# A change to a kernel

A Trainium2 kernel in raw Bass. Each change is traced through the code before it is run; then its result is given, and at the end why.

## The inputs

From the reference program:

~~~python
D_MODEL = 1024
BATCH = 1
SEQ = 256
DEPTH = 2
F32 = jnp.float32
RMS_EPS = 1e-6
NEG = -1e30
N_ATTN_HEADS = 8
ATTN_HEAD_DIM = 64
ATTN_WIDTH = N_ATTN_HEADS * ATTN_HEAD_DIM
REL_BUCKETS = 32
REL_MAX_DIST = 1024
SSD_HEADS = 24
SSD_HEAD_DIM = 64
SSD_INNER = SSD_HEADS * SSD_HEAD_DIM
SSD_GROUPS = 4
SSD_STATE = 128
SSD_CONV = 4
SSD_CHUNK = 128
SSD_XBC = SSD_INNER + 2 * SSD_GROUPS * SSD_STATE
SWA_KV_HEADS = 2
SWA_WINDOW = 128
SWA_BLOCK = 128
GDN_HEADS = 12
GDN_HEAD_DIM = 128
GDN_INNER = GDN_HEADS * GDN_HEAD_DIM
GDN_CONV = 4
GDN_CHUNK = 64
MOBA_BLOCK = 256
MOBA_TOPK = 3
MOBA_QBLOCK = 128
FFN_DIM = 2816
FFN_CONV = 3
MIX_WIDTH = SSD_INNER + ATTN_WIDTH
AB_SIZES = (SSD_INNER, SSD_XBC, SSD_HEADS, ATTN_WIDTH, SWA_KV_HEADS * ATTN_HEAD_DIM, SWA_KV_HEADS * ATTN_HEAD_DIM)
AB_COLS = sum(AB_SIZES)
AB_SPLITS = tuple(int(v) for v in np.cumsum(AB_SIZES)[:-1])
CD_COLS = sum(CD_SIZES)
CD_SPLITS = tuple(int(v) for v in np.cumsum(CD_SIZES)[:-1])
~~~

The reference program's inputs, by name, type and shape:

~~~text
x: float32 [1, 256, 1024]
c: float32 [1, 1024]
rel_bias: float32 [32, 8]
norm_w: float32 [2, 4, 1024]
ada_w: float32 [2, 1024, 6144]
ada_b: float32 [2, 6144]
ab_w_in: float32 [1, 1024, 4888]
ab_w_out: float32 [1, 2048, 1024]
ssd_conv_w: float32 [1, 4, 2560]
ssd_conv_b: float32 [1, 2560]
ssd_dt_bias: float32 [1, 24]
ssd_a_log: float32 [1, 24]
ssd_d: float32 [1, 24]
ssd_norm_w: float32 [1, 1536]
swa_sinks: float32 [1, 8]
cd_w_in: float32 [1, 1024, 7704]
cd_w_out: float32 [1, 2048, 1024]
gdn_conv_w: float32 [1, 4, 4608]
gdn_dt_bias: float32 [1, 12]
gdn_a_log: float32 [1, 12]
gdn_norm_w: float32 [1, 128]
ffn_w_up: float32 [2, 1024, 5632]
ffn_conv_w: float32 [2, 3, 5632]
ffn_conv_b: float32 [2, 5632]
ffn_w_down: float32 [2, 2816, 1024]
~~~

## The kernel

This version passes the check below. Parts that the changes do not touch are left out, as marked.

~~~python
from contextlib import ExitStack
import numpy as np
import concourse.bass as bass
from concourse import mybir
F32 = mybir.dt.float32
F32R = mybir.dt.float32r
ACT = mybir.ActivationFunctionType
ALU = mybir.AluOpType
AX = mybir.AxisListType
ds = bass.ds
P = 128
D_MODEL, SEQ = 1024, 256
DT = D_MODEL // P
NB = SEQ // P
AH, AD = 8, 64
SSD_H, SSD_P, SSD_G = 24, 64, 4
HPG = SSD_H // SSD_G
GH, GD, GC = 12, 128, 64
# ... lines 19 to 21 left out
XBC_T, ZT, GQ_T, MIX_T = 20, 12, 36, 16
# ... lines 23 to 30 left out
PARTS, UNITS = layout()
# ... lines 32 to 42 left out
ROW = {"dt_bias0": 0, "a_log0": 24, "d": 48, "sinks": 72, "dt_bias1": 80, "a_log1": 92}
ROW_COLS = 104
# ... lines 45 to 83 left out
def build(nc, w_dram, ada_dram, x_dram, prm_dram, row_dram, cst_dram, bucket_dram, rel_dram, scratch, out_dram):
    with ExitStack() as ctx:
        sem = lambda name: ctx.enter_context(nc.semaphore(name))
        cursor = [-(-nc.sbuf_base // 32) * 32]
        def sb(name, shape, dt=F32, at=None):
            size = int(np.prod(shape[1:])) * 4
            off = cursor[0] if at is None else at
            t = nc.alloc_sbuf_tensor_at(name, [P] + list(shape[1:]), dt, offset=off)
            if at is None:
                cursor[0] += -(-size // 32) * 32
            return t
# ... lines 95 to 98 left out
        KB = 1024
        x = sb("x", [P, DT, SEQ])
        h_hi = sb("h_hi", [P, DT, SEQ], F32R)
        h_lo = sb("h_lo", [P, DT, SEQ], F32R)
# ... lines 103 to 107 left out
        rows = sb("rows", [P, ROW_COLS])
# ... lines 109 to 115 left out
        arena = region(78 * KB)
# ... lines 117 to 120 left out
        ada_long = sb("ada_long", [P, 8, 8, P], at=arena + 30 * KB)
        ada_out1 = sb("ada_out1", [P, 6, 8, P], at=arena + 12 * KB)
        ada_sum = sb("ada_sum", [P, 2, 2, P], at=extra + 10 * KB)
        assert cursor[0] <= nc.sbuf_usable_end, (cursor[0], nc.sbuf_usable_end)
        conv0 = sb("conv0", [P, XBC_T, SEQ], at=arena)
        conv1 = sb("conv1", [P, GQ_T, SEQ], at=arena)
        convs = (conv0, conv1)
        zs = sb("zs", [P, ZT, SEQ], at=arena + 36 * KB)
        sq = sb("sq", [P, DT, SEQ], at=arena)
        yr = sb("yr", [P, DT, SEQ], at=arena + 8 * KB)
        yg = sb("yg", [P, 2, SEQ], at=arena + 24 * KB)
        yv = sb("yv", [P, 2, SEQ], at=arena + 26 * KB)
        prod = sb("prod", [P, 2, SEQ], at=arena + 28 * KB)
        prm_rows = sb("prm_rows", [P, PRM_G, P], at=arena + 20 * KB)
# ... lines 135 to 140 stand in the diff
        att_k = sb("att_k", [P, 4, SEQ], at=at_lo + 4 * KB)
        att_v = sb("att_v", [P, NB, 512], at=at_lo + 8 * KB)
        bias = sb("bias", [P, AH, SEQ], at=arena + 48 * KB)
        hankels = (sb("hankel0", [P, AH, SEQ], at=arena + 20 * KB), sb("hankel1", [P, AH, SEQ], at=at_hi))
        xs_tok = sb("xs_tok", [P, NB, 1536], at=arena + 20 * KB)
        b_tok = sb("b_tok", [P, SSD_G, P], at=arena + 32 * KB)
        cb = sb("cb", [P, NB, SSD_G, P], at=arena + 48 * KB)
        h_in = sb("h_in", [P, 1536], at=arena + 52 * KB)
        xd = sb("xd", [P, 1536], at=arena + 58 * KB)
        lmat = sb("lmat", [P, 2, 4, P], at=arena + 64 * KB)
        mmat = sb("mmat", [P, 2, 4, P], at=arena + 68 * KB)
        cexp = sb("cexp", [P, 2, 4, P], at=arena + 72 * KB)
# ... lines 153 to 175 left out
        PB = [ctx.enter_context(nc.psum_tensor(f"proj{i}", [P, 512], F32)) for i in range(4)]
        AB = [ctx.enter_context(nc.psum_tensor(f"acc{i}", [P, 512], F32)) for i in range(4)]
        BANKS = PB + AB
        ada_ps = AB[3]
        def C(name, a=0, n=None, p0=0, p1=P):
            n = n or 128
            return cst[p0:p1, CST[name] + a:CST[name] + a + n]
# ... lines 183 to 185 left out
        in_landed = [sem(f"in_landed{i}") for i in range(5)]
        bias_vec_stored, hankel_landed, out_stored = sem("bias_vec_stored"), sem("hankel_landed"), sem("out_stored")
        w_landed = [sem(f"w_landed{i}") for i in range(4)]
        ada_landed = [sem(f"ada_landed{i}") for i in range(8)]
        w_rounded, w_split, w_used = sem("w_rounded"), sem("w_split"), sem("w_used")
        ada_terms, ada_added, mods_read = sem("ada_terms"), sem("ada_added"), sem("mods_read")
        act_step, dve_step = sem("act_step"), sem("dve_step")
        rel_ones, prm_turned, prm_ready, c_ready = (sem(n) for n in ("rel_ones", "prm_turned", "prm_ready", "c_ready"))
        vec_mm, vec_copied, hankel_mm, bias_ready = (sem(n) for n in ("vec_mm", "vec_copied", "hankel_mm", "bias_ready"))
        squares, sums, roots, scaled, h_rounded, h_ready, x_ready = (
            sem(n) for n in ("squares", "sums", "roots", "scaled", "h_rounded", "h_ready", "x_ready"))
        inv_rms, spread, y_scaled = sem("inv_rms"), sem("spread"), sem("y_scaled")
# ... lines 198 to 203 stand in the diff
        s_turned, s_copied, s_out, s_rounded, s_ready = (
            sem(n) for n in ("s_turned", "s_copied", "s_out", "s_rounded", "s_ready"))
        gate_abs, gate_exp, gate_ln, gate_ready = (sem(n) for n in ("gate_abs", "gate_exp", "gate_ln", "gate_ready"))
        d_item_mm, d_item, d_cum_mm, d_cum, d_tail, d_xd = (sem(n) for n in ("ssd_item_mm", "ssd_item", "ssd_cum_mm", "ssd_cum", "ssd_tail", "ssd_xd"))
        d_decay_mm, d_diff, d_decay, d_mmat, d_y_mm, d_y = (
            sem(n) for n in ("ssd_decay_mm", "ssd_diff", "ssd_decay", "ssd_mmat", "ssd_y_mm", "ssd_y"))
        d_gated, d_sq, d_sum, d_root, d_inv, d_spread, d_mix, d_rounded, mix_ready = (
            sem(n) for n in ("ssd_gated", "ssd_sq", "ssd_sum", "ssd_root", "ssd_inv", "ssd_spread", "ssd_mix", "ssd_rounded", "mix_ready"))
        n_sq, n_sum, n_root, n_inv, n_spread, n_unit = (
            sem(n) for n in ("l2_sq", "l2_sum", "l2_root", "l2_inv", "l2_spread", "l2_unit"))
        v_turned, v_copied, k_turned, k_copied = (sem(n) for n in ("v_turned", "v_copied", "k_turned", "k_copied"))
        g_cum_mm, g_cum, g_tail, g_tot = (sem(n) for n in ("gdn_cum_mm", "gdn_cum", "gdn_tail", "gdn_total"))
        g_decay_mm, g_diff, g_decay, g_gram_mm, g_gram = (
            sem(n) for n in ("gdn_decay_mm", "gdn_diff", "gdn_decay", "gdn_gram_mm", "gdn_gram"))
        i_off, i_y_mm, i_y, i_y_bd, i_z_mm, i_zt_mm, i_inv, i_bd = (
            sem(n) for n in ("inv_off", "inv_y_mm", "inv_y", "inv_y_bd", "inv_z_mm", "inv_zt_mm", "inv_done", "inv_bd"))
        g_scaled = sem("gdn_scaled")
        c_ks_mm, c_resid, c_tr_mm, c_vnew, c_o_mm, c_o, c_u_mm, c_state = (
            sem(n) for n in ("scan_ks_mm", "scan_resid", "scan_tr_mm", "scan_vnew", "scan_o_mm", "scan_o", "scan_u_mm", "scan_state"))
        o_sqd, o_root, o_scaled, o_turned, o_mixed, o_rounded = (
            sem(n) for n in ("o_sqd", "o_root", "o_scaled", "o_turned", "o_mixed", "o_rounded"))
        o_split = sem("o_split")
        freed = {}
# ... lines 227 to 240 left out
        banks = {n: BANKS[bank_id(n)] for n in freed}
        before = {n: max((m for m in freed if m < n and bank_id(m) == bank_id(n)), default=None) for n in freed}
# ... lines 243 to 255 left out
        def w_half(n, a):
            s = (2 * n + a) % 4
            return w_hi[:, s], w_lo[:, s], raw[:, n % 4, 4 * a:4 * a + 4]
# ... lines 259 to 265 left out
        def S(name, a=0, n=48, p0=0, p1=P):
            names.setdefault(name, len(names))
            assert len(names) <= 36
            return small[p0:p1, names[name], a:a + n]
        def bc(ap, *shape):
            return ap.broadcast_to(list(shape))
        def one(ap):
            return ap.rearrange("p (a t) -> p a t", a=1)
        last_copy = {q: freed[PARTS[q][0] + PARTS[q][1] - 1][1] for q in ("k0", "v0", "z0", "k1", "v1", "z1")}
        O_BANK = (AB[3], PB[2])
        Y_BANK = (AB[2], AB[3], PB[2])
        FIRST_AFTER = [PARTS[q][0] % 4 for q in ("dt0", "up0", "up0", "dt1", "dt1", "up1", "up1", "up1")]
        SUM_BANK = [PB[(f + 2) % 4] for f in FIRST_AFTER]
        ROW_BANK = [PB[(f + 1) % 4] for f in FIRST_AFTER]
        ADA_BANK = {"q0": PB[3], "k0": PB[3], "v0": PB[3], "out0": PB[2], "down0": PB[0], "q1": PB[3], "k1": PB[3], "v1": PB[3],
                    "out1": PB[1], "down1": PB[2]}
        ADA_AFTER = {("q0", 3): 16, ("k0", 0): 18, ("v0", 0): 20, ("down0", 3): 52, ("down0", 21): 70, ("q1", 3): 72,
                     ("k1", 1): 74, ("k1", 3): 76, ("v1", 1): 78, ("down1", 3): 92, ("down1", 21): 94}
        for k in range(5, 17, 2):
            ADA_AFTER["out0", k], ADA_AFTER["out1", k] = 40 + k - 5, 80 + k - 5
        def k_tail(name, k):
# ... lines 287 to 289 left out
            return k >= count if isinstance(k, int) else count <= 4
        V_BANK = (PB[0], PB[1])
        OUT_STEPS = [(g, b) for g in range(GH // 4) for b in range(NB)]
        SCAN = [(c, g) for c in range(SEQ // GC) for g in range(GH // 4)]
        block = ctx.enter_context(nc.Block())
        @block.sync
        def _(sp):
            def load_w(n, i=0):
                if n >= 4:
                    sp.wait_ge(w_split, 8 * i + 2 * n - 6)
# ... lines 300 to 309 left out
            def stream(n0, end):
                if end - n0 >= 4:
                    with sp.Fori(0, (end - n0) // 4) as i:
                        for j in range(4):
                            load_w(n0 + j, i)
                for n in range(n0 + (end - n0) // 4 * 4, end):
                    load_w(n)
# ... lines 317 to 319 left out
            sp.dma_start(prm_rows[:, :, :], prm_dram).then_inc(in_landed[0], 16)
            sp.dma_start(cst[:, :], cst_dram).then_inc(in_landed[1], 16)
            for m in range(4):
                load_ada(m)
            sp.dma_start(x[:, :, :], x_dram).then_inc(in_landed[2], 16)
            for m in range(4, 8):
                load_ada(m)
            sp.dma_start(rows[:, :], row_dram.broadcast_to([P, ROW_COLS])).then_inc(in_landed[3], 16)
            sp.dma_start(bucket[0:33, :, :], bucket_dram).then_inc(in_landed[4], 16)
            sp.dma_start(rel[0:32, :], rel_dram).then_inc(in_landed[4], 16)
# ... lines 330 to 406 left out
        def _(pe):
            def mm(out, a, b, start=True, stop=True):
                return pe.matmul(out, a, b, start=start, stop=stop, skip_group_check=True)
# ... lines 410 to 414 left out
            def ada_sums(m, i, bank, first=False):
                p = ada_pair(m)
                pe.wait_ge(ada_terms, 8 * p + 8 + 16 * i)
                if not isinstance(i, int):
                    pe.nop(nofuse=True)
                for q in range(2):
                    last = mm(bank[:, 0:P], ada_sum[:, p % 2, q], C("pick", P - 1 - m - q) if isinstance(i, int) else
                              cst[:, ds(CST["pick"] + P - 1 - m - q - 4 * i, P)], first and q == 0, True)
                last.then_inc(ada_added, 2)
            def ada_with(name, k, i, j):
                if isinstance(k, int) and (name, k) in ADA_AFTER:
                    m = ADA_AFTER[name, k]
# ... lines 427 to 435 stand in the diff
                        pe.wait_ge(s, 4 * per * i + at)
                    for a in range(2):
                        pe.wait_ge(w_split, 8 * i + 2 * n + a + 1)
# ... lines 439 to 455 stand in the diff
                else:
                    for k in some:
                        step(k, 0, k)
            def project_values(some):
                n0, cnt = PARTS["v1"]
                for k in some:
                    if k == 0:
                        for n in (n0, n0 + 1):
                            s, at, _ = freed[before[n]]
                            pe.wait_ge(s, at)
                    for a in range(2):
                        pe.wait_ge(w_split, 2 * (n0 + k) + a + 1)
                        hi, lo, _ = w_half(n0 + k, a)
# ... lines 469 to 473 left out
                        last.then_inc(w_used, 1)
                    ada_with("v1", k, 0, k)
            def accumulate(name, ready, first_ready, at):
                n0, cnt = PARTS[name]
                def step(k, i, j):
# ... lines 479 to 481 left out
                    for a in range(2):
                        pe.wait_ge(w_split, 8 * i + 2 * n + a + 1)
                        hi, lo, _ = w_half(n, a)
# ... lines 485 to 490 left out
                        last.then_inc(w_used, 1)
# ... lines 492 to 501 left out
            def keep_busy(event, count, width):
                n = PARTS[("dt0", "up0", "up0", "dt1", "dt1", "up1", "up1")[event]][0]
                s, at, _ = freed[before[n]] if before[n] is not None else (prm_ready, 1, 1)
# ... lines 505 to 507 left out
            def root_mean_square(event):
# ... lines 509 to 513 left out
                spread_rows(ROW_BANK[event], S("inv_rms", 0, 2)).then_inc(spread, 1)
            def bias_tiles(layer):
                pe.wait_ge(hankel_landed, 16 * (layer + 1))
                for q in range(4):
                    last = mm(AB[q][:, :], C("reverse"), hankels[layer][:, 2 * q:2 * q + 2, :])
                last.then_inc(hankel_mm, 1)
            def attention(layer):
# ... lines 521 to 525 left out
                pe.wait_ge(copied, last_copy[f"k{layer}"])
                for h in range(AH):
                    p0, t = AD * (h % 2), h // 2
                    q_, k_ = att_q[p0:p0 + AD, t], att_k[p0:p0 + AD, t if layer else h // 4]
                    if h >= 3:
# ... lines 531 to 536 stand in the diff
                        ada_unit(22 + 2 * m, PB[3])
                        ada_unit(23 + 2 * m, PB[3])
                        if m < 2:
                            project("z0", some=(m + 1,))
                else:
                    project_values((2, 3))
                    pe.wait_ge(s_biased, 32)
                    for m in range(6):
                        if m >= 4:
                            pe.wait_ge(v_copied, m - 3)
                        for q in range(4):
                            b, h = (4 * m + q) // GH, (4 * m + q) % GH
                            last = pe.transpose(AB[m % 4][:, q * P:q * P + P], conv1[:, 24 + h, b * P:b * P + P], C("ident"))
                        last.then_inc(v_turned, 1)
                    pe.wait_ge(v_copied, 6)
                pe.wait_ge(copied, last_copy[f"v{layer}"])
                def values(h):
# ... lines 554 to 561 left out
                    mm(o[:, P:2 * P], att_v[:, 1, c0:c0 + AD], pt[:, P:2 * P], False, True).then_inc(s_out, 1)
# ... lines 563 to 586 left out
            def ssd():
# ... lines 588 to 592 left out
                for m in range(7):
                    bank = item(m)
# ... lines 595 to 600 left out
                for b in range(NB):
                    bank = item(7 + b)
# ... lines 603 to 609 left out
                mm(PB[2][:, 48:72], C("ones"), S("da", 0, 24)).then_inc(d_cum_mm, 1)
# ... lines 611 to 613 left out
                for g in range(SSD_G):
                    mm(item(9 + g)[:, 0:384], b_tok[:, g], xd[:, 384 * g:384 * g + 384]).then_inc(d_item_mm, 1)
# ... lines 616 to 667 left out
            def gdn():
# ... lines 669 to 684 left out
                for m in range(3):
                    for w, rhs in ((0, 12), (1, 0)):
                        bank = 2 * m + w
                        if bank >= 4:
                            pe.wait_ge(g_gram, bank - 3)
# ... lines 690 to 699 left out
                for lv in range(LEVELS):
                    for m in range(3):
# ... lines 702 to 704 left out
                        stacks(BANKS[m], of, iv if lv else (lambda s: C("ident_chunk", 0, GC)), m).then_inc(i_y_mm, 1)
# ... lines 706 to 776 left out
            pe.wait_ge(in_landed[0], 16)
            pe.wait_ge(in_landed[1], 16)
            for g in range(PRM_G):
                last = pe.transpose(PB[g // 4][:, (g % 4) * P:(g % 4 + 1) * P], prm_rows[:, g, :], C("ident"))
# ... lines 781 to 787 left out
            pe.wait_ge(in_landed[4], 32)
            pe.wait_ge(rel_ones, 1)
            for v in range(2):
                last = mm(AB[v][0:AH, 0:384], rel[0:33, :], bucket[0:33, v, :])
            last.then_inc(vec_mm, 1)
# ... lines 793 to 806 stand in the diff
            root_mean_square(1)
# ... lines 808 to 821 stand in the diff
                project("q1", some=(k,))
                lengths(2 * k)
                lengths(2 * k + 1)
            for k in range(4):
                project("k1", some=(k,))
# ... lines 827 to 830 left out
            attention(1)
            gdn()
            accumulate("out1", mix_ready, MIX_T, lambda k: k if not isinstance(k, int) or k < 12 else k + 6)
            root_mean_square(5)
# ... lines 835 to 841 stand in the diff
        def _(act):
            chain = [0]
            def link(ins):
                chain[0] += 1
                ins.then_inc(act_step, 1)
                act.wait_ge(act_step, chain[0])
            def round_half(n, a, i=0):
# ... lines 849 to 852 left out
                if 2 * n + a >= 4:
                    act.wait_ge(w_used, 8 * i + 2 * n + a - 3)
                hi, _, src = w_half(n, a)
                act.activation(hi, src, ACT.Copy).then_inc(w_rounded, 1)
            def stream(name, before=None, after=None, some=None):
                n0, cnt = PARTS[name]
                def step(k, i, j):
                    n = n0 + j
                    round_half(n + 2, 0, i)
                    if before is not None:
                        act.wait_ge(w_used, 8 * i + 2 * n + 2)
                        act.nop(nofuse=True)
                        before(k, i, j, banks[n][:, 0:SEQ])
                    round_half(n + 2, 1, i)
                    if after is not None and j:
                        after(k - 1, i, j - 1)
                if some is None:
                    units(act, name, step)
                else:
                    for k in some:
                        step(k, 0, k)
                if after is not None:
                    after(cnt - 1, 0, cnt - 1)
            def conv(layer):
                dst, base = convs[layer], layer * XBC_T
                cnt = (XBC_T, GQ_T)[layer]
                def first(k, i, j, ps):
                    w = prm[:, ds(PRM[f"conv{layer}_w"] + 3 * cnt + k, 1)]
                    b = prm[:, ds(PRM["conv0_b"] + k, 1)] if layer == 0 else 0.0
                    act.activation(dst[:, ds(k, 1), :], one(ps), ACT.Identity, bias=b, scale=w).then_inc(conv_first, 1)
                def silu(k, i, j):
                    act.wait_ge(conv_taps, 3 * (base + k) + 3)
                    act.nop(nofuse=True)
                    act.activation(dst[:, ds(k, 1), :], dst[:, ds(k, 1), :], ACT.Silu).then_inc(conv_done, 1)
                stream(f"conv{layer}", first, silu)
            def up(layer):
                base = 2 * FT * layer
                def first(k, i, j, ps):
# ... lines 891 to 894 left out
                    act.activation((yv if half else yg)[:, s], ps, ACT.Identity, bias=b, scale=w).then_inc(up_first, 1)
                def finish(k, i, j):
# ... lines 897 to 901 left out
                    else:
                        act.wait_ge(prod_done, FT * layer + pair + 1)
                        act.nop(nofuse=True)
                        act.activation(a_hi[:, ds(pair, 1), :], prod[:, s:s + 1], ACT.Copy).then_inc(g_rounded, 1)
                stream(f"up{layer}", first, finish)
            def copy_unit(fn, dst):
                return lambda k, i, j, ps: act.activation(dst(k), ps, fn).then_inc(copied, 1)
# ... lines 909 to 911 left out
            def pre_norm(event, layer, which, after):
                for q in range(4):
                    if after is None:
                        if q == 0:
                            act.wait_ge(in_landed[2], 16)
# ... lines 917 to 925 left out
                norm = 2 * layer + which
                for k in range(DT):
                    act.wait_ge(scaled, DT * norm + k + 1)
                    act.activation(h_hi[:, k], yr[:, k], ACT.Identity, bias=mods[:, layer, 3 * which, k:k + 1]).then_inc(h_rounded, 1)
            def post_norm(event, name):
                for q in range(4):
                    act.wait_ge(w_used, 2 * (PARTS[name][0] + PARTS[name][1]) - (1 if q < 2 else 0))
                    act.activation(sq[:, 2 * q:2 * q + 2].rearrange("p a t -> p (a t)"), AB[q][:, :], ACT.Square).then_inc(squares, 2)
                root(event)
            def attention(layer):
# ... lines 936 to 948 left out
                else:
                    stream("v1", some=(2, 3))
                    act.wait_ge(w_used, 2 * (PARTS["v1"][0] + 4))
                    for b in range(NB):
                        act.activation(att_v[:, b], V_BANK[b][:, :], ACT.Copy).then_inc(copied, 2)
                    for m in range(6):
                        act.wait_ge(v_turned, m + 1)
                        b, h = 4 * m // GH, 4 * m % GH
                        act.activation(v_tok[:, b, h:h + 4].rearrange("p a b -> p (a b)"), AB[m % 4][:, :], ACT.Copy).then_inc(v_copied, 1)
                for h in range(AH):
# ... lines 959 to 961 left out
                    act.activation(probs_t[:, h % 2], AB[h % 3][:, 0:384], ACT.Copy).then_inc(s_copied, 1)
# ... lines 963 to 965 left out
            def attention_out(layer, t):
                act.wait_ge(s_out, AH * layer + 2 * t + 2)
                act.activation(a_hi[:, 18 + t], O_BANK[t % 2][:, 0:SEQ], ACT.Copy).then_inc(s_rounded, 1)
            def gates(layer):
                n = 48 if layer == 0 else 24
                heads = (SSD_H, GH)[layer]
                act.wait_ge(gate_abs, layer + 1)
                act.activation(S("e", 0, n), S("abs", 0, n), ACT.Exp, scale=-1.0).then_inc(gate_exp, 1)
                act.activation(S("a", 0, heads), rows[:, ROW[f"a_log{layer}"]:ROW[f"a_log{layer}"] + heads], ACT.Exp).then_inc(gate_exp, 1)
                act.activation(S("be", 0, 24), S("bx", 0, 24), ACT.Exp, scale=-1.0).then_inc(gate_exp, 1)
                act.wait_ge(gate_ln, layer + 1)
                act.activation(S("ln", 0, n), S("u", 0, n), ACT.Ln).then_inc(gate_exp, 1)
            def copy_z(k, i, j, ps):
                act.activation(zs[:, k], ps, ACT.Copy).then_inc(copied, 1)
            def z_to_silu(k, i, j, ps):
                act.activation(zs[:, k], ps, ACT.Silu).then_inc(copied, 1)
            def silu_z():
                act.wait_ge(copied, last_copy["z0"])
                for g in range(4):
                    act.activation(zs[:, 3 * g:3 * g + 3], zs[:, 3 * g:3 * g + 3], ACT.Silu).then_inc(z_silu, 1)
            def ssd():
                flat = lambda ap: ap.rearrange("p a b -> p (a b)")
                def item(m, dst, width=512):
                    act.wait_ge(d_item_mm, m + 1)
                    act.activation(dst, AB[m % 4][:, 0:width], ACT.Copy).then_inc(d_item, 1)
# ... lines 991 to 1018 left out
                for g in range(SSD_G):
                    act.wait_ge(d_mix, g + 1)
                    act.activation(a_hi[:, 3 * g:3 * g + 3], y_mix[:, 3 * g:3 * g + 3], ACT.Copy).then_inc(d_rounded, 1)
            def square(n):
                if n >= 3:
                    act.wait_ge(n_sum, n - 2)
                act.activation(g_sq[:, n % 3], conv1[:, 2 * n:2 * n + 2], ACT.Square).then_inc(n_sq, 1)
# ... lines 1026 to 1031 left out
            def gdn():
# ... lines 1033 to 1038 left out
                halves = (slice(0, GC), slice(GC, P))
# ... lines 1040 to 1047 left out
                for lv in range(1, LEVELS):
                    for m in range(3):
                        s8 = slice(8 * m, 8 * m + 8)
                        act.wait_ge(i_y_mm, 3 * lv + m + 1)
                        if lv < LEVELS - 1:
                            act.activation(flat(step_y[:, s8]), BANKS[m][:, :], ACT.Copy).then_inc(i_y, 1)
# ... lines 1054 to 1063 left out
                for n, (c, g) in enumerate(SCAN):
                    b, r = c // 2, slice((c % 2) * GC, (c % 2) * GC + GC)
                    act.wait_ge(c_o_mm, n + 1)
                    for q in range(4):
                        act.activation(o_sq[r, b, 4 * g + q], BANKS[4 + n % 2][r, q * GD:q * GD + GD], ACT.Square,
                                       accum_out=S("o_rms", b * GH + 4 * g + q, 1, r.start, r.stop)).then_inc(o_sqd, 1)
                    act.activation(o_tok[r, b, 4 * g:4 * g + 4], BANKS[4 + n % 2][r, :].rearrange("p (a d) -> p a d", a=4),
                                   ACT.Copy).then_inc(c_o, 1)
                act.wait_ge(o_sqd, 48)
                act.activation(S("o_rms", 0, 24), S("o_rms", 0, 24), ACT.Sqrt, bias=EPS, scale=1.0 / GD).then_inc(o_root, 1)
                for n, (g, b) in enumerate(OUT_STEPS):
                    act.wait_ge(o_mixed, n + 1)
                    act.activation(a_hi[:, 4 * g:4 * g + 4, b * P:b * P + P], o_t[:, n % 3], ACT.Copy).then_inc(o_rounded, 1)
            def key0(k, i, j, ps):
                for kv in range(2):
                    for half in range(2):
# ... lines 1080 to 1088 stand in the diff
                        act.wait_ge(hankel_mm, layer + 1)
                        if layer == 0:
                            act.wait_ge(bias_vec_stored, 16)
                    last = act.activation(bias[:, 2 * q:2 * q + 2].rearrange("p a b -> p (a b)"), AB[q][:, :], ACT.Copy)
                last.then_inc(bias_ready, 1)
                query = lambda k, i, j, ps: act.activation(att_q[:, j], ps, ACT.Copy, scale=AD ** -0.5).then_inc(copied, 1)
                if layer == 0:
                    stream("q0", query)
                    stream("k0", key0)
                else:
                    act.wait_ge(conv_done, XBC_T + GQ_T)
                    square(0)
                    square(1)
                    square(2)
                    for k in range(8):
                        if k < 4:
                            stream("q1", query, some=(k,))
                        else:
                            stream("k1", copy_unit(ACT.Copy, lambda k: att_k[:, k]), some=(k - 4,))
                        for n in (2 * k + 3, 2 * k + 4):
                            if n < 12:
                                square(n)
                        if k == 6:
                            act.wait_ge(n_sum, 12)
                            act.activation(S("l2", 0, 48), PB[2][:, 0:48], ACT.Sqrt, bias=EPS).then_inc(n_root, 1)
# ... lines 1114 to 1119 stand in the diff
            act.wait_ge(prm_ready, 1)
            act.wait_ge(c_zeroed, 1)
            act.activation(c_cols[:, :], prm[:, PRM["c"]:PRM["c"] + 8], ACT.Silu)
            act.activation(c_silu[:, :, C_COL], prm[:, PRM["c"]:PRM["c"] + 8], ACT.Silu).then_inc(c_ready, 1)
            pre_norm(0, 0, 0, None)
            mixer(0)
# ... lines 1126 to 1131 left out
            mixer(1)
# ... lines 1133 to 1138 left out
        def _(dve):
            chain = [0]
            def link(ins):
                chain[0] += 1
                ins.then_inc(dve_step, 1)
                dve.wait_ge(dve_step, chain[0])
            def fl(ap):
                return ap.rearrange("p a b -> p (a b)")
            def split_half(n, a, i=0):
                if n >= UNITS:
                    return
                hi, lo, src = w_half(n, a)
                dve.wait_ge(w_rounded, 8 * i + 2 * n + a + 1)
                dve.tensor_tensor(lo, src, hi.bitcast(F32), ALU.subtract).then_inc(w_split, 1)
            def ada_term(m, k, i=0):
# ... lines 1154 to 1161 left out
                else:
                    dve.wait_ge(ada_terms, 8 * p + k + 16 * i)
                    dve.scalar_tensor_tensor(dst, w, c_, dst, ALU.mult, ALU.add).then_inc(ada_terms, 1)
            def stream(name, work=None, after=None, some=None):
                n0, cnt = PARTS[name]
                def step(k, i, j):
                    n = n0 + j
                    halves = [lambda a=a: split_half(n + 2, a, i) for a in range(2)]
                    if name in ADA_WITH and not k_tail(name, k):
                        m, t = ADA_WITH[name] + j // 2 * 2 - 2 * (name[:-1] == "out"), 4 * (j % 2)
                        ada_term(m, t, i)
                        halves.pop(0)()
                        ada_term(m, t + 1, i)
                        halves.pop(0)()
                        ada_term(m, t + 2, i)
                        ada_term(m, t + 3, i)
                    if work is not None:
                        work(k, i, j, banks[n][:, 0:SEQ], halves)
                    for half in halves:
                        half()
                    if after is not None and j:
                        after(k - 1, i, j - 1)
                if some is None:
                    units(dve, name, step)
                else:
                    for k in some:
                        step(k, 0, k)
                if after is not None:
                    after(cnt - 1, 0, cnt - 1)
            def taps(dst, w, ps, width, done, base, between):
                for s in range(1, width):
                    if s > 1 and between:
                        between.pop(0)()
                    if s > 1:
# ... lines 1196 to 1207 stand in the diff
                def work(k, i, j, ps, halves):
                    half, s = j % 2, j // 2 % 2
                    y = (yv if half else yg)[:, s]
                    col = half * FT + 2 * i + j // 2
                    dve.wait_ge(up_first, base + k + 1)
                    taps(lambda t: y[:, t], lambda tap: prm[:, ds(PRM["up_w"] + (3 * layer + tap) * 2 * FT + col, 1)],
                         lambda t: ps[:, t], 3, up_taps, 2 * (base + k), halves)
                    if half:
                        halves.pop(0)()
                        dve.wait_ge(gelu_done, FT * layer + 2 * i + j // 2 + 1)
                        dve.wait_ge(up_taps, 2 * (base + k) + 2)
                        dve.tensor_tensor(prod[:, s], yg[:, s], y, ALU.mult).then_inc(prod_done, 1)
# ... lines 1220 to 1226 left out
            def read_mods(a, b, bank):
                dve.wait_ge(ada_added, b)
                m = mods[:, :, :, :].rearrange("p l s k -> p (l s k)")
                dve.tensor_tensor(m[:, a:b], bank[:, a:b], prm[:, PRM["ada_b"] + a:PRM["ada_b"] + b], ALU.add).then_inc(mods_read, 1)
# ... lines 1231 to 1244 left out
            def pre_norm(event, layer, which):
                inverse_root(event)
                norm = 2 * layer + which
                def rest(k):
                    dve.wait_ge(h_rounded, DT * norm + k + 1)
                    dve.scalar_tensor_tensor(h_lo[:, k], yr[:, k], mods[:, layer, 3 * which, k:k + 1], h_hi[:, k].bitcast(F32),
                                             ALU.add, ALU.subtract).then_inc(h_ready, 1)
# ... lines 1252 to 1258 left out
            def post_norm(event, layer, which):
                done = 8 * (2 * layer + which)
# ... lines 1261 to 1267 left out
                dve.wait_ge(y_scaled, done + 4)
                def add(q):
                    dve.wait_ge(y_scaled, done + 5 + q)
                    dve.tensor_tensor(x[:, 2 * q:2 * q + 2], x[:, 2 * q:2 * q + 2], yr[:, 2 * q:2 * q + 2], ALU.add).then_inc(x_ready, 2)
# ... lines 1272 to 1276 left out
            def attention(layer):
# ... lines 1278 to 1289 left out
                two = lambda t: S(t, 0, 16).rearrange("p (a b) -> p a b", a=2)
# ... lines 1291 to 1308 left out
            def gates(layer):
                n, heads = (48, SSD_H) if layer == 0 else (24, GH)
# ... lines 1311 to 1313 left out
                dve.tensor_scalar(S("relu", 0, n), S("dtx", 0, n), 0.0, None, ALU.max).then_inc(gate_abs, 1)
# ... lines 1315 to 1317 left out
                dve.tensor_scalar(S("be1", 0, 24), S("be", 0, 24), 1.0, None, ALU.add).then_inc(gate_ln, 1)
# ... lines 1319 to 1326 left out
                two = lambda t: S(t, 0, n).rearrange("p (a b) -> p a b", a=2)
                a_ = bc(S("a", 0, heads).rearrange("p (a b) -> p a b", a=1), P, 2, heads)
                dve.scalar_tensor_tensor(two("da"), two("dt"), -1.0, a_, ALU.mult, ALU.mult).then_inc(gate_ready, 1)
# ... lines 1330 to 1417 left out
            def gdn():
                stack = lambda ap, n: bc(ap.rearrange("p (s d) -> p s d", d=1), ap.shape[0], ap.shape[1], n)
                keep = bc(C("keep_chunk", 0, GC).rearrange("p (a d) -> p a d", a=1), P, 4, GC)
                for n in range(6):
                    dve.wait_ge(g_decay_mm, n + 1)
                    ps = PB[n % 2][:, :].rearrange("p (a d) -> p a d", a=4)
# ... lines 1424 to 1434 left out
                ident = bc(C("ident_chunk", 0, GC).rearrange("p (a d) -> p a d", a=1), P, 8, GC)
# ... lines 1436 to 1458 left out
                for b in range(NB):
                    t = conv1[:, 12:12 + GH, b * P:b * P + P]
                    dve.tensor_tensor(t, t, egc[:, b * GH:b * GH + GH], ALU.mult).then_inc(g_scaled, 1)
                for lv in range(LEVELS):
                    if lv == 0:
                        for m in range(3):
                            s8 = slice(8 * m, 8 * m + 8)
                            dve.wait_ge(i_y_mm, m + 1)
                            dve.tensor_tensor(inv[:, s8], ident, three(BANKS[m]), ALU.subtract).then_inc(i_inv, 1)
# ... lines 1468 to 1493 left out
                def values(n):
# ... lines 1495 to 1497 left out
                    dve.tensor_tensor(v_new[r, c % 2, g], BANKS[2 + n % 2][r, :].rearrange("p (a d) -> p a d", a=4),
                                      stack(S("beta", b * GH + 4 * g, 4, r.start, r.stop), GD), ALU.mult).then_inc(c_vnew, 1)
# ... lines 1500 to 1531 left out
                def scale(n):
                    g, b = OUT_STEPS[n]
                    o = o_tok[:, b, 4 * g:4 * g + 4]
                    dve.tensor_tensor(o, o, stack(S("o_inv", b * GH + 4 * g, 4), GD), ALU.mult).then_inc(o_scaled, 1)
# ... lines 1536 to 1538 left out
                dve.wait_ge(copied, last_copy["z1"])
                scale(0)
                scale(1)
                for n, (g, b) in enumerate(OUT_STEPS):
# ... lines 1543 to 1546 left out
                        dve.wait_ge(o_split, n - 2)
                    dve.scalar_tensor_tensor(o_t[:, n % 3], PB[1 + n % 3][:, :].rearrange("p (a t) -> p a t", a=4),
                                             prm[:, PRM["gdn_norm"]:PRM["gdn_norm"] + 1],
                                             zs[:, 4 * g:4 * g + 4, b * P:b * P + P], ALU.mult, ALU.mult).then_inc(o_mixed, 1)
                    if n:
# ... lines 1552 to 1575 stand in the diff
                    dve.wait_ge(n_root, 1)
                    link(dve.reciprocal(S("l2_inv", 0, 48), S("l2", 0, 48)))
                    dve.tensor_scalar(S("l2_inv", 0, 24), S("l2_inv", 0, 24), GD ** -0.5, None, ALU.mult).then_inc(n_inv, 1)
                    stream("k1", some=(3,))
                else:
                    stream("k0")
                if layer == 0:
                    for k in range(8):
                        ada_term(20, k)
                    stream("v0")
                    attention(0)
                    ssd()
                    read_mods(16, 40, PB[3])
                    make_gain(0, 1, 2)
                    make_gain(0, 2, 2)
                else:
                    lengths()
                    attention(1)
                    read_mods(72, 80, PB[3])
                    gdn()
                stream(f"out{layer}")
# ... lines 1597 to 1639 left out
        def _(pool):
# ... lines 1641 to 1646 left out
            for b in range(NB):
                t = conv1[:, 0:GH, b * P:b * P + P]
                pool.tensor_tensor(t, t, egc[:, b * GH:b * GH + GH], ALU.mult).then_inc(g_scaled, 1)
# ... lines 1650 to 1662 left out
def kernel(**inputs):
# ... lines 1664 to 1673 left out
        both = np.stack([unit_columns(w, 0, FT), unit_columns(w, FT * P, FT)], axis=2)
# ... lines 1675 to 1683 left out
    rows = np.concatenate([v[k].reshape(1, -1) for k in ("ssd_dt_bias", "ssd_a_log", "ssd_d", "swa_sinks", "gdn_dt_bias",
# ... lines 1685 to 1699 left out
~~~

## The check

Each version is built for the chip and then run in the instruction-level simulator with its race detector on. The run must end, and the outputs must be finite and agree with the reference within bounds. A version can fail by a data race, a semaphore race, a deadlock, NaN or inf, wrong values, a read of memory that it has not written, or a refusal by the build. The simulator fills memory that was never written with NaN and refuses most reads of bytes that still belong to an earlier tile.

## Change 1, to the kernel above

~~~diff
--- before.py
+++ after.py
@@ -135,6 +135,8 @@
         bucket = sb("bucket", [P, 2, 384], at=arena + 24 * KB)
         rel = sb("rel", [P, 8], at=arena + 20 * KB + PRM_G * 512)
         bias_vec = sb("bias_vec", [P, 2, 384], at=arena + 27 * KB)
+        dt_rows = sb("dt_rows", [P, SEQ], at=arena + 60 * KB)
+        v_rows = sb("v_rows", [P, SEQ], at=arena + 61 * KB)
         scores = sb("scores", [P, AH, 384], at=at_hi)
         probs_t = sb("probs_t", [P, 2, 384], at=at_hi + 12 * KB)
         att_q = sb("att_q", [P, 4, SEQ], at=at_lo)
@@ -198,6 +200,7 @@
         z_silu, zeroed, c_zeroed = sem("z_silu"), sem("zeroed"), sem("c_zeroed")
         dt_read, conv_first, conv_taps, conv_done = (sem(n) for n in ("dt_read", "conv_first", "conv_taps", "conv_done"))
         copied = sem("copied")
+        dt_copied, dt_turned, v0_copied, v0_turned = (sem(n) for n in ("dt_copied", "dt_turned", "v0_copied", "v0_turned"))
         up_first, up_taps, gelu_done, prod_done, g_rounded, g_ready = (
             sem(n) for n in ("up_first", "up_taps", "gelu_done", "prod_done", "g_rounded", "g_ready"))
         s_scored, s_biased, s_max, s_exp, s_norm = (sem(n) for n in ("s_scored", "s_biased", "s_max", "s_exp", "s_norm"))
@@ -427,9 +430,32 @@
                     ada_sums(m, 0, ADA_BANK[name], m in (16, 40, 52, 72, 80, 92))
                 elif name in ADA_WITH and not k_tail(name, k) and not isinstance(k, int) and j % 2:
                     ada_sums(ADA_WITH[name] + j - 3, i, ADA_BANK[name])
-            def project(name, token=False, norm=None, some=None):
+            def project_pair(n, norm):
+                for m in (n, n + 1):
+                    if before[m] is not None:
+                        s, at, _ = freed[before[m]]
+                        pe.wait_ge(s, at)
+                for t in range(8):
+                    pe.wait_ge(h_ready, 8 * norm + t + 1)
+                    for m in (n, n + 1):
+                        if t % 4 == 0:
+                            pe.wait_ge(w_split, 2 * m + t // 4 + 1)
+                        hi, lo, _ = w_half(m, t // 4)
+                        for p_, (u, v) in enumerate(((hi, h_hi), (hi, h_lo), (lo, h_hi))):
+                            last = mm(banks[m][:, 0:SEQ], u[:, t % 4], v[:, t], t == 0 and p_ == 0, t == 7 and p_ == 2)
+                            if (m, t, p_) in ((n, 3, 2), (n, 7, 2), (n + 1, 7, 0), (n + 1, 7, 2)):
+                                last.then_inc(w_used, 1)
+            def turn_dt(layer):
+                bank = banks[PARTS[f"dt{layer}"][0]]
+                pe.wait_ge(dt_copied, layer + 1)
+                for b in range(NB):
+                    last = mm(bank[:, SEQ + 24 * b:SEQ + 24 * b + 24], dt_rows[:, b * P:b * P + P], C("ident", 0, 24))
+                last.then_inc(dt_turned, 1)
+            def project(name, some=None, done=0):
                 n0 = PARTS[name][0]
                 def step(k, i, j):
+                    if isinstance(k, int) and k < done:
+                        return
                     n = n0 + j
                     if before[n] is not None:
                         s, at, per = freed[before[n]]
@@ -439,17 +465,11 @@
                         hi, lo, _ = w_half(n, a)
                         for q in range(4):
                             t = 4 * a + q
-                            if norm is not None and isinstance(k, int) and k == 0:
-                                pe.wait_ge(h_ready, 8 * norm + t + 1)
                             for p_, (u, v) in enumerate(((hi, h_hi), (hi, h_lo), (lo, h_hi))):
-                                st, en = t == 0 and p_ == 0, t == 7 and p_ == 2
-                                if token:
-                                    for b in range(NB):
-                                        c = slice(b * P, b * P + P)
-                                        last = mm(banks[n][:, c], v[:, t, c], u[:, q], st and b == 0, en)
-                                else:
-                                    last = mm(banks[n][:, 0:SEQ], u[:, q], v[:, t], st, en)
+                                last = mm(banks[n][:, 0:SEQ], u[:, q], v[:, t], t == 0 and p_ == 0, t == 7 and p_ == 2)
                         last.then_inc(w_used, 1)
+                    if name[:-1] == "conv" and isinstance(k, int) and k == 1:
+                        turn_dt(int(name[-1]))
                     ada_with(name, k, i, j)
                 if some is None:
                     units(pe, name, step)
@@ -531,6 +551,11 @@
                         pe.wait_ge(s_biased, 2 * (n8 + h - 2))
                     mm(AB[h % 3][:, 0:SEQ], q_[:, P:2 * P], k_[:, 0:SEQ])
                     mm(AB[h % 3][:, SEQ:SEQ + P], q_[:, 0:P], k_[:, 0:P]).then_inc(s_scored, 1)
+                    if layer == 0 and h == 2:
+                        pe.wait_ge(v0_copied, 1)
+                        for b in range(NB):
+                            last = pe.transpose(banks[PARTS["v0"][0]][:, SEQ + b * P:SEQ + b * P + P], v_rows[:, b * P:b * P + P], C("ident"))
+                        last.then_inc(v0_turned, 1)
                 if layer == 0:
                     project("z0", some=(0,))
                     for m in range(3):
@@ -793,14 +818,14 @@
             pe.wait_ge(prm_ready, 1)
             root_mean_square(0)
             pe.wait_ge(mods_read, 1)
-            project("dt0", token=True, norm=0)
-            project("conv0")
+            project_pair(PARTS["dt0"][0], 0)
+            project("conv0", done=1)
             pe.wait_ge(vec_copied, 1)
             bias_tiles(0)
             pe.wait_ge(conv_taps, 3 * XBC_T)
             project("q0")
             project("k0")
-            project("v0", token=True)
+            project("v0")
             attention(0)
             ssd()
             accumulate("out0", mix_ready, 0, lambda k: k if not isinstance(k, int) or k < 12 else k + 6)
@@ -808,14 +833,15 @@
             keep_busy(1, 2, 512)
             root_mean_square(2)
             keep_busy(2, 2, 256)
-            project("up0", norm=1)
+            project_pair(PARTS["up0"][0], 1)
+            project("up0", done=2)
             accumulate("down0", g_ready, 0, lambda k: k)
             root_mean_square(3)
             keep_busy(3, 2, 512)
             root_mean_square(4)
             keep_busy(4, 2, 256)
-            project("dt1", token=True, norm=2)
-            project("conv1")
+            project_pair(PARTS["dt1"][0], 2)
+            project("conv1", done=1)
             bias_tiles(1)
             pe.wait_ge(conv_taps, 3 * (XBC_T + GQ_T))
             for k in range(4):
@@ -835,7 +861,8 @@
             keep_busy(5, 2, 512)
             root_mean_square(6)
             keep_busy(6, 2, 256)
-            project("up1", norm=3)
+            project_pair(PARTS["up1"][0], 3)
+            project("up1", done=2)
             accumulate("down1", g_ready, FT, lambda k: k)
             root_mean_square(7)
         @block.scalar
@@ -1080,9 +1107,13 @@
                         last = act.activation(att_k[half * AD:half * AD + AD, kv], ps[kv * AD:kv * AD + AD], ACT.Copy)
                 last.then_inc(copied, 1)
             def values(k, i, j, ps):
-                act.activation(att_v[:, :, P * j:P * j + P], ps.rearrange("p (b c) -> p b c", b=NB), ACT.Copy).then_inc(copied, 1)
+                act.activation(v_rows[:, :], ps, ACT.Copy).then_inc(v0_copied, 1)
+            def turned_values():
+                act.wait_ge(v0_turned, 1)
+                act.activation(att_v[:, :, 0:P], banks[PARTS["v0"][0]][:, SEQ:2 * SEQ].rearrange("p (b c) -> p b c", b=NB),
+                               ACT.Copy).then_inc(copied, 1)
             def mixer(layer):
-                stream(f"dt{layer}")
+                stream(f"dt{layer}", lambda k, i, j, ps: act.activation(dt_rows[:, :], ps, ACT.Copy).then_inc(dt_copied, 1))
                 conv(layer)
                 for q in range(4):
                     if q == 0:
@@ -1114,6 +1145,7 @@
                     lengths()
                 if layer == 0:
                     stream("v0", values)
+                    turned_values()
                 attention(layer)
                 (ssd, gdn)[layer]()
                 stream(f"out{layer}")
@@ -1196,12 +1228,25 @@
                         dve.wait_ge(done, base + s - 1)
                     dve.scalar_tensor_tensor(dst(slice(s, SEQ)), ps(slice(0, SEQ - s)), w(width - 1 - s), dst(slice(s, SEQ)),
                                              ALU.mult, ALU.add).then_inc(done, 1)
+            def read_dt(layer):
+                heads = (SSD_H, GH)[layer]
+                dve.wait_ge(dt_turned, layer + 1)
+                dve.wait_ge(in_landed[3], 16)
+                v = banks[PARTS[f"dt{layer}"][0]][:, SEQ:SEQ + 48].rearrange("p (b c) -> p b c", b=NB)
+                two = lambda t: S(t, 0, 2 * heads).rearrange("p (a b) -> p a b", a=2)
+                r0 = ROW[f"dt_bias{layer}"]
+                b_ = bc(rows[:, r0:r0 + heads].rearrange("p (a b) -> p a b", a=1), P, 2, heads)
+                if layer:
+                    link(dve.tensor_copy(two("bx"), v[:, :, 0:heads]))
+                dve.tensor_tensor(two("dtx"), v[:, :, layer * heads:(layer + 1) * heads], b_, ALU.add).then_inc(dt_read, 1)
             def conv(layer):
                 dst, base, cnt = convs[layer], layer * XBC_T, (XBC_T, GQ_T)[layer]
                 def work(k, i, j, ps, halves):
                     dve.wait_ge(conv_first, base + k + 1)
                     taps(lambda t: dst[:, ds(k, 1), t], lambda tap: prm[:, ds(PRM[f"conv{layer}_w"] + tap * cnt + k, 1)],
                          lambda t: one(ps[:, t]), 4, conv_taps, 3 * (base + k), halves)
+                    if isinstance(k, int) and k == 1:
+                        read_dt(layer)
                 stream(f"conv{layer}", work)
             def up(layer):
                 base = 2 * FT * layer
@@ -1552,24 +1597,10 @@
                         o_rest(n - 1)
                 o_rest(5)
                 mark_attention(1)
-            def read_dt(layer):
-                def work(k, i, j, ps, halves):
-                    heads = (SSD_H, GH)[layer]
-                    n = PARTS[f"dt{layer}"][0]
-                    dve.wait_ge(w_used, 2 * n + 2)
-                    dve.wait_ge(in_landed[3], 16)
-                    v = ps.rearrange("p (b c) -> p b c", b=NB)
-                    two = lambda t: S(t, 0, 2 * heads).rearrange("p (a b) -> p a b", a=2)
-                    r0 = ROW[f"dt_bias{layer}"]
-                    b_ = bc(rows[:, r0:r0 + heads].rearrange("p (a b) -> p a b", a=1), P, 2, heads)
-                    if layer:
-                        link(dve.tensor_copy(two("bx"), v[:, :, 0:heads]))
-                    dve.tensor_tensor(two("dtx"), v[:, :, layer * heads:(layer + 1) * heads], b_, ALU.add).then_inc(dt_read, 1)
-                stream(f"dt{layer}", work)
+            def mixer(layer):
+                stream(f"dt{layer}")
+                conv(layer)
                 dve.wait_ge(dt_read, layer + 1)
-            def mixer(layer):
-                read_dt(layer)
-                conv(layer)
                 stream(f"q{layer}")
                 if layer:
                     stream("k1", some=(0, 1, 2))
~~~

### Trace

1. Hunks in order.
   - Adds `dt_rows` (arena+60 KB, 1 KB) and `v_rows` (arena+61 KB, 1 KB).
   - Adds semaphores `dt_copied, dt_turned, v0_copied, v0_turned`.
   - Adds `project_pair` (two units interleaved by `t`) and `turn_dt`. `project` loses `token` and `norm`, gains `done`, and calls `turn_dt` after conv k=1.
   - PE `attention(0)` gains two transposes of `v_rows` at h=2.
   - dt0, up0, dt1 and up1 now begin with a pair; `v0` becomes an ordinary projection.
   - ACT copies dt into `dt_rows`, v into `v_rows`, then the turned v into `att_v`.
   - DVE `read_dt` moves into conv k=1 and reads columns 256:304.

2. Do the `w_used` counts of a pair keep their meaning? With n=0, the increments fall at (0,3,2)=1, (0,7,2)=2, (1,7,0)=3, (1,7,2)=4. The Trainium skill's TensorE page says matmuls complete in program order. Value 3 must mean unit 1 half 0 is free, and its last use was t=3. ACT reuses the slot of (1,0) with `w_used` at least 2·3+0−3=3. The counts hold.

3. Can the pair starve for weights? It waits `w_split` for m=n+1, a=1: 2n+4. That split needs a rounding that waits `w_used` at least 2(n+1)+1−3=2n, met before the pair starts. For n=0 this is 0. No cycle.

4. Does dt reach its readers? ACT waits `w_used` 2n+2, copies bank dt columns 0:256 and increments `dt_copied`. PE `turn_dt` waits `layer + 1` and multiplies `dt_rows[:, b*P:b*P+P]` (128 channels by 128 tokens) by `C("ident", 0, 24)`. That gives tokens by 24 at columns 256:280 and 280:304. DVE views 48 columns as 2 by 24: layer 0 takes 0:24, layer 1 takes 0:12 and 12:24. Each output is a single start matmul, so clearing the bank's bits harms no open sum. Shapes and values agree.

5. Can `read_dt` deadlock? DVE conv k=1 waits `dt_turned` after its taps; with width 4, two halves have been popped at s=2 and s=3. PE issues `turn_dt` after conv k=1, which needs earlier splits and `dt_copied`. `dt_read` is still awaited on DVE after conv. How dt's bank is freed is in left-out lines. Nothing printed closes a cycle.

6. Is k=1 of conv a Python integer, so that `turn_dt` and `read_dt` are issued at all? `units` is left out. `if after is not None and j` needs a static first trip, and `("down0", 3)` in `ADA_AFTER` needs static early trips of another part. This points to a static head, and no printed line contradicts it.

7. v0: ACT copies [channel, token] to `v_rows`; PE at h=2 transposes each 128-token block to columns 256+128b, fp32 to fp32, giving [token, channel]. ACT waits `v0_turned`, writes `att_v[:, :, 0:P]` and increments `copied` once, as before. Scores h=0 to 2 need no later ACT work in the printed lines. PE's `values` waits `last_copy["v0"]`. This closes.

8. Bytes at 60 to 62 KB: `ada_long` spans 30 to 62 KB and `xd` 58 to 64 KB. Is `dt_rows` written over live ada data? PE waits `mods_read` 1 before dt0, so the first sums have been read; later loads are left out. `xd` is written in ssd, after PE products that follow the transposes. `bias` ends at 56 KB. No printed overlap is live.

9. Banks of the pair. `before[m]` protects against the previous unit of each bank, but the norm uses banks as well. `FIRST_AFTER` gives f = first unit % 4, `SUM_BANK` is PB[f+2] and `ROW_BANK` is PB[f+1]. For event 0, f=0: `spread_rows(ROW_BANK[event], ...)` puts the broadcast inverse rms into PB[1]. The pair writes units 0 and 1. Unit 0 goes to PB[0]; unit 1, if its bank follows the same modulo 4 that `FIRST_AFTER` uses, goes to PB[1], the row bank. The same holds for up0, dt1 and up1, with units f and f+1.

10. When is the row bank last read? `pre_norm` makes `yr[:, k]` with the row factor and signals `scaled`; ACT rounds it into `h_hi[:, k]`; DVE's `rest(k)` then writes `h_lo[:, k]` and signals `h_ready`. Before the change, unit n waited `h_ready` through 8·norm+8 in its own t loop, so unit n+1 touched PB[f+1] only after all eight tiles. Those eight transitively follow all eight `scaled` reads.

11. In `project_pair`, the first matmul of m=n+1 runs at t=0, after only `h_ready >= 8 * norm + 1` and `w_split`. Is something else holding it until `scaled` 8? `before[n+1]` names at most an older unit, and `mods_read` precedes the scaling. The printed PE lines hold no wait on `scaled`.

12. Could DVE have finished all eight scalings before the first `rest`? The loop at 1252 to 1258 is left out. `rest(k)` as a separate function, waiting on ACT per tile, is the form used for interleaving, like `o_rest(n - 1)` inside a loop with a trailing `o_rest(5)`. Under that form, after `rest(0)` DVE still reads PB[f+1] for later tiles while PE writes unit n+1 there. The matmul would also overwrite columns 0:256. If all scalings came first, or the row were copied to SBUF, the access would be ordered; the printed lines do not show either.

13. The Trainium skill's PSUM page says a TensorE write and a VectorE access to one bank and quadrant at once raise `PSUM_COLLISION`, and that the hardware does not arbitrate. A wait on one `h_ready` increment does not order the later row reads.

14. Weighing: weight counts, dt turning, v turning and arena reuse close on the printed lines, apart from the static-head and left-out ada questions. The likely failure is the pair's second unit starting in `ROW_BANK` after the first h tile while DVE still scales later tiles from it. It would be met first at dt0, as an unordered bank access; wrong values would only follow from it. The forecast is a data race, with the remaining doubt in the left-out scaling loop.

Verdict before the run: it fails with a data race (chance of passing: 27 in 100).

### Result

The version failed with a data race.

~~~text
PsumBankConflict: PSUM bank conflict (core 0): PE WRITE(proj1) and the earlier DVE READ(proj1) both use PSUM bank 1, partitions 0-31, and nothing orders them: the earlier instruction is DVE instruction #51 and engine PE is only synchronized with DVE instructions through #48.
Prior Instruction I-9729 : DVE TensorScalarPtr out=[dt.float32@yr_74_set+1024:[[2048, 128], [1, 256]]] in=[dt.float32@x_49_set+1024:[[2048, 128], [1, 256]], dt.float32@gain_59_set+4:[[64, 128], [1, 1]], dt.float32@proj1_set:[[512, 128], [1, 256]]] op0=AluOpType.mult reverse0=False op1=AluOpType.mult reverse1=False apply_transpose=False is_tensor_scalar_addr=False is_scalar_tensor_tensor=True is_tensor_tensor_scan=False negate_second_output=False  update:S[scaled]++1
Current Instruction I-1011 :  PE Matmult wait:S[w_split]>=3 out=[dt.float32@proj1_set:[[512, 128], [1, 256]]] in=[dt.float32r@h_hi_50_set:[[2048, 128], [1, 256]], dt.float32r@w_hi_53_set+1024:[[2048, 128], [1, 128]]] start_tensor_calc=True stop_tensor_calc=False tile_size=(128, 128) tile_position=(0, 0) 
~~~

## Trying a fix

Steps 9 to 12 found this fault: `proj1` is `PB[1]`, both `ROW_BANK[0]` and unit 1's bank. DVE #51 reads it scaling tile 4 (offsets 1024 and 4), while PE, at `w_split` 3, is synchronized through #48. The bank needs all eight `scaled` increments, whichever norm calls `project_pair`.

~~~diff
--- before.py
+++ after.py
@@ -441,4 +441,6 @@
                         if t % 4 == 0:
                             pe.wait_ge(w_split, 2 * m + t // 4 + 1)
+                        if t == 0 and m == n + 1:
+                            pe.wait_ge(scaled, DT * norm + DT)
                         hi, lo, _ = w_half(m, t // 4)
                         for p_, (u, v) in enumerate(((hi, h_hi), (hi, h_lo), (lo, h_hi))):
~~~

`scaled` rises once per tile, so `DT * norm + DT` covers every row-bank read before unit n+1 starts, in all four pairs. The scalings and the ACT roundings need nothing from the pair, so the wait should close no cycle. The matmul order and the `w_used` counts stay. Left-out lines leave some doubt: later `ada_long` loads near `dt_rows`, the static head of `units` and the freeing of the dt bank could hide a second fault. Chance of passing: 80 in 100.

The patched version passed the check.

The patched version passed the simulator check but was not run on a chip. The wait cures the fault: the row bank's last read must precede unit n+1's first write. It gives up overlap, since PE, in order, also holds unit n's tiles 1 to 7 until `scaled` is complete. Starting unit n+1 some tiles later would hold back less of unit n.

## Why change 1 failed

The message shows the deciding rule at work: a wait orders an engine only behind the instructions it covers, so one `h_ready` increment says nothing of scalings issued after it. Before the change dt0 waited `h_ready` through 8 inside its own loop, which protected the row. On a chip the Trainium skill's PSUM page expects `PSUM_COLLISION` and wrong data from the read, and the matmul also overwrites row values still needed.

The trace in hindsight. Steps 9 to 13 decided it and hold. Step 12 inferred the interleaving of `rest(k)` from left-out lines; the message bears it out, since PE had waited for an `h_ready` and a scaling still came later. Step 11's "`mods_read` precedes the scaling" also rested on lines not printed. The static head in step 6, the freeing of dt's bank in step 5 and the later ada loads in step 8 were open doubts. The patched version keeps all of those parts and passed, so none of them fails it in the simulator.

To carry over. When two projection units are interleaved so that the second starts earlier, check what else still reads the second unit's PSUM bank, here the norm's broadcast row, and whether the waits before its first write cover the last such read.
